# A change to a kernel

A Trainium2 kernel in Tile for eight cores. Each change is traced through the code before it is run; then its result is given, and at the end why.

## The inputs

From the reference program:

~~~python
D_MODEL = 1024
BATCH = 1
SEQ = 1024
DEPTH = 1
D_PLE = 256
RET_HEAD_DIM = 128
RET_WIDTH = D_MODEL // 2
RET_HEADS = RET_WIDTH // RET_HEAD_DIM
RET_CHUNK = 128
RWKV_HEAD_DIM = 64
RWKV_WIDTH = D_MODEL - RET_WIDTH
RWKV_HEADS = RWKV_WIDTH // RWKV_HEAD_DIM
DECAY_LORA = 64
AAA_LORA = 64
GATE_LORA = 128
D_FF = ((8 * D_MODEL + 3 * 256 - 1) // (3 * 256)) * 256
RET_COLS = 4 * RET_WIDTH
RWKV_COLS = 3 * RWKV_WIDTH + DECAY_LORA + AAA_LORA + GATE_LORA
IN_COLS = RET_COLS + RWKV_COLS
NORM_EPS = 1e-6
RET_GN_EPS = 1e-5
RWKV_GN_EPS = 64e-5
kernel_name = "hybrid_retention_rwkv7_parallel_heads"
_first_inputs = setup_float32
_narrow_inputs = setup_float32
~~~

The reference program's inputs, by name, type and shape, before any split over the cores:

~~~text
x: bfloat16 [1, 1024, 1024]
p: bfloat16 [1, 1, 1024, 256]
norm_mix_w: bfloat16 [1, 1024]
w_in: bfloat16 [1, 1024, 3840]
ret_norm_w: bfloat16 [1, 512]
rw_mu: bfloat16 [1, 1792]
rw_w0: bfloat16 [1, 512]
rw_w2: bfloat16 [1, 64, 512]
rw_a0: bfloat16 [1, 512]
rw_a2: bfloat16 [1, 64, 512]
rw_g2: bfloat16 [1, 128, 512]
rw_k_k: bfloat16 [1, 512]
rw_k_a: bfloat16 [1, 512]
rw_r_k: bfloat16 [1, 8, 64]
rw_ln_w: bfloat16 [1, 512]
rw_ln_b: bfloat16 [1, 512]
w_o: bfloat16 [1, 1024, 1024]
norm_ffn_w: bfloat16 [1, 1024]
w_gate: bfloat16 [1, 1024, 2816]
w_up: bfloat16 [1, 1024, 2816]
w_down: bfloat16 [1, 2816, 1024]
norm_ple_w: bfloat16 [1, 1024]
w_ple_gate: bfloat16 [1, 1024, 1024]
w_ple_up: bfloat16 [1, 256, 1024]
final_norm_w: bfloat16 [1024]
~~~

## The kernel

This version passes the check below. Parts that the changes do not touch are left out, as marked.

~~~python
from contextlib import ExitStack
import numpy as np
import ml_dtypes
import concourse.bass as bass
from concourse import mybir
from concourse.libnrt import PhysicalAddress
from concourse.replica_groups import get_dma_mask_from_physical, logical_to_physical_core_id
BF = mybir.dt.bfloat16
F32 = mybir.dt.float32
ALU = mybir.AluOpType
ACT = mybir.ActivationFunctionType
ALL8 = ("core_a", "core_b", "hbm")
GROUPS = [list(range(8))]
LC = 0.5 * float(np.exp(-0.5))
# ... lines 15 to 31 left out
    ident = np.eye(128, dtype=np.float32)
# ... lines 33 to 36 left out
    le = (i[:, None] <= i[None, :]).astype(np.float32)
    gt = (i[:, None] > i[None, :]).astype(np.float32)
    sel1 = np.zeros((128, 64), np.float32)
# ... lines 40 to 47 left out
    pack = np.concatenate([ident, rot, lt, le, gt, sel1, ident64, half, gtc, idc], axis=1).astype(bf)
    pos = np.arange(1024, dtype=np.float64)
    ang = 1.0 / (10000.0 ** np.linspace(0.0, 1.0, 64))
    ph = np.repeat(ang.astype(np.float32), 2)[:, None].astype(np.float64) * pos[None, :]
# ... lines 52 to 58 left out
def kernel(tc, ins, outs):
    nc = tc.nc
    out = outs[0]
    V, S, G, PE, SP = nc.vector, nc.scalar, nc.gpsimd, nc.tensor, nc.sync
    pid = nc.partition_id()
# ... lines 64 to 68 left out
    def mm(o, l, r, start=True, stop=True, skip=False):
        return PE.matmul(o, lhsT=l, rhs=r, start=start, stop=stop, skip_group_check=skip)
    chain = []
    def wdma(o, i, window=2):
# ... lines 73 to 84 left out
    with wpool as wp, pool as kp, ExitStack() as wu_stack, tc.psum_pool(name="ps1", bufs=1) as pp:
        wg = wp.tile([128, 8, 2816], BF, name="wg")
        wo = wp.tile([128, 8, 1024], BF, name="wo")
        pack = kp.tile([128, 898], BF, name="pack")
        xo = kp.tile([128, 1024], BF, name="xo")
        nmr = kp.tile([8, 128], BF, name="nmr")
        vr = kp.tile([25, 128], BF, name="vr")
        vecf = kp.tile([128, 40], F32, name="vecf")
        mixT = [kp.tile([128, 4, 128], BF, name=f"mixT{h}") for h in range(2)]
        up = kp.tile([128, 1024], BF, name="up")
# ... lines 95 to 101 stand in the diff
        lt = pack[:, 256:384]
        le = pack[:, 384:512]
        sel1 = pack[:, 640:704]
        sel0 = pack[:, 704:768]
        half = pack[:, 768:770]
        gtc = pack[:, 770:834]
        idc = pack[:, 834:898]
        SP.dma_start(out=xo[:], in_=ins["x"][0])
        SP.dma_start(out=nmr[:], in_=ins["norm_mix_w"][0].rearrange("(k p) -> k p", p=128))
        SP.dma_start(out=pack[:], in_=pack_d[:, :])
# ... lines 112 to 122 stand in the diff
            rcol = p1.tile([128, 3], F32, name="rcol")
            wa2 = p1.tile([128, 64], BF, name="wa2")
# ... lines 125 to 127 left out
            lnw = p1.tile([128, 64], BF, name="lnw")
            lnb = p1.tile([128, 64], BF, name="lnb")
            rnw = p1.tile([128, 512], BF, name="rnw")
            win = ins["w_in"][0].rearrange("(k p) c -> p k c", p=128)
            V.memset(ones[:], 1.0)
# ... lines 133 to 138 stand in the diff
            def late(o, i):
                d = S.dma_start(out=o, in_=i)
# ... lines 141 to 145 left out
                )
            def twice(n):
# ... lines 148 to 154 stand in the diff
            SP.dma_start(out=twice(2), in_=dup(mu[bass.ds(1024 + pid * 64, 64)].rearrange("(o p) -> o p", o=1)))
            for n, name in ((4, "rw_w0"), (5, "rw_a0"), (6, "rw_k_k"), (7, "rw_k_a")):
# ... lines 157 to 162 left out
            wdma(w4[:, :, 0:64], win[:, :, bass.ds(2048 + pid * 64, 64)])
            wdma(w4[:, :, 64:128], win[:, :, bass.ds(2560 + pid * 64, 64)])
            wdma(w3[:, :, 64:128], win[:, :, bass.ds(3072 + pid * 64, 64)])
            wdma(w3[:, :, 0:64], win[:, :, bass.ds(1024 + pid * 64, 64)])
# ... lines 167 to 173 stand in the diff
            wdma(lnb[:], ins["rw_ln_b"][0:1, :].partition_broadcast(128))
            wdma(rnw[:], ins["ret_norm_w"][0:1, :].partition_broadcast(128))
            wdma(wgate[:], win[:, :, 1536:2048])
            wdma(g2[:], ins["rw_g2"][0])
# ... lines 178 to 183 left out
            wur = ins["w_up"][0].rearrange("(k p) f -> p k f", p=128)
            def wload(dst, src):
                for f0 in range(0, 2816, 512):
                    fn = min(512, 2816 - f0)
                    for k in range(0, 8, 4):
                        wdma(dst[:, k : k + 4, f0 : f0 + fn], src[:, k : k + 4, f0 : f0 + fn])
            wload(wg, wgr)
            wdma(fnw[:], ins["final_norm_w"].rearrange("(o d) -> o d", o=1).partition_broadcast(128))
            if True:
                def bank(n, b, dt=F32, w=512):
                    return pp.tile([128, w], dt, name=n, tag=f"b{b}", bufs=1)
                class Two:
                    def __init__(self, n, b):
                        self.t = [bank(f"{n}_{h}", b + h) for h in range(2)]
                    def __getitem__(self, idx):
                        p, f = idx
# ... lines 200 to 209 stand in the diff
                V.tensor_scalar(xn[:], xo[:], st[:, 2:3], None, op0=ALU.mult)
                pnm = bank("pnm", 1, BF, 40)
                PE.transpose(pnm[:, 0:8], nmr[:], ident[0:8, 0:8])
                V.tensor_copy(vecf[:, 16:24], pnm[:, 0:8])
                pt = bank("ptx", 0, BF, 1024)
                for k in range(8):
                    PE.transpose(pt[:, k * 128 : (k + 1) * 128], xn[:, k * 128 : (k + 1) * 128], ident)
                xnO = p1.tile([128, 8, 128], BF, name="xnO")
                V.tensor_tensor(
                    xnO[:], pt[:].rearrange("p (k t) -> p k t", k=8), vecf[:, 16:24].unsqueeze(2).broadcast_to([128, 8, 128]), op=ALU.mult
# ... lines 220 to 230 stand in the diff
                om = p1.tile([128, 10], F32, name="om")
                V.tensor_scalar(om[:, 0:4], vecf[:, 0:4], -1.0, 1.0, op0=ALU.mult, op1=ALU.add)
                V.tensor_scalar(om[:, 4:6], vecf[:, 4:6], 0.5, None, op0=ALU.mult)
                V.tensor_scalar(om[:, 6:7], vecf[:, 6:7], -1.0, None, op0=ALU.mult)
                V.tensor_scalar(om[:, 7:8], vecf[:, 7:8], 0.5, None, op0=ALU.mult)
# ... lines 236 to 241 stand in the diff
                def fil(n):
                    for _ in range(min(n, len(queue))):
                        queue.pop(0)()
                def proj_one(dst, w, h, k):
                    mm(
                        dst[:].rearrange("p (r t) -> p r t", r=4),
                        w[:, k, 0:128],
                        xnA[:, 1 + 4 * h : 5 + 4 * h, k, :],
                        start=(k == 0),
                        stop=(k == 7),
                    )
                def proj(dst, w, h):
                    for k in range(8):
                        proj_one(dst, w, h, k)
                def wt(n):
                    return p1.tile([128, 512], BF, name=n, tag="s_" + n, bufs=1)
                def c64(n, tag, bufs=2):
                    return p1.tile([128, 8, 64], BF, name=n, tag=tag, bufs=bufs)
                def flat(t):
                    return t[:].rearrange("p c t -> p (c t)")
                def f32(n):
# ... lines 263 to 269 stand in the diff
                kn, sq, at, am, bt, m_, kt, rt, rkk = (wt(n) for n in ("kn", "sq", "at", "am", "bt", "m_", "kt", "rt", "rkk"))
                bb, k2 = am, m_
                ta, Gp, Gi, Gf = (s1(n) for n in ("ta", "Gp", "Gi", "Gf"))
                r_ = p1.tile([128, 512], BF, name="r_")
                k_ = p1.tile([128, 512], BF, name="k_")
                vtok = p1.tile([128, 8, 128], BF, name="vtok")
                Wa = p1.tile([128, 8, 128], BF, name="Wa")
# ... lines 277 to 295 left out
                        rs2 = pm.tile([128, 1024], BF, name="rs" + nm, tag="rp", bufs=5)
# ... lines 297 to 299 left out
                def v_tok():
                    pv = bank("pv", 5, BF, 1024)
                    for c in range(8):
# ... lines 303 to 315 stand in the diff
                    V.tensor_scalar(gdb[:], gd[:], 0.5, 0.5, op0=ALU.mult, op1=ALU.add)
                mats = {}
                def masked(nm, lh, rh, mask):
                    psm = Two("psm" + nm, 6)
                    for c in range(8):
                        H, t0 = where(c)
                        T = slice(t0, t0 + 128)
                        mm(psm[ALLP, c * 128 : (c + 1) * 128], lh[H, T], rh[H, T])
                    dst = p1.tile([128, 8, 128], BF, name=nm + "T", tag="m_" + nm, bufs=1)
                    for g in range(2):
                        G4 = slice(4 * g, 4 * g + 4)
                        mb = mask.unsqueeze(1).broadcast_to([128, 4, 128])
                        if nm == "ak":
                            V.tensor_tensor(dst[:, G4], psm.t[g][:].rearrange("p (c t) -> p c t", c=4), mb, op=ALU.mult)
                        else:
# ... lines 331 to 337 stand in the diff
                    XT12 = c64("XT12", "XT12", 1)
                    G.tensor_copy(XT12[P2], idc[P2].unsqueeze(1).broadcast_to([64, 8, 64]))
                    S.copy(XT12[0:64].rearrange("p c t -> p (c t)"), p21[0:64, :])
                    mats["XT12"] = XT12
                def w_keys():
# ... lines 343 to 356 left out
                def tokens(nm, src):
                    ptt = bank("pt" + nm, 5, BF)
                    for j in range(4):
                        PE.transpose(ptt[:, j * 128 : (j + 1) * 128], src[:, j * 128 : (j + 1) * 128], ident)
                    tk = p1.tile([128, 4, 128], BF, name=nm)
                    S.copy(tk[:].rearrange("p j f -> p (j f)"), ptt[:])
                    mats[nm] = tk
                def where(c):
                    g, j = divmod(c, 4)
                    return slice(64 * g, 64 * g + 64), j * 128
                def block_mm(dst, lh, rh, start=True):
                    for c in range(8):
# ... lines 369 to 388 stand in the diff
                def shift4(s, h):
                    P, H = slice(64 * s, 64 * s + 64), slice(64 * h, 64 * h + 64)
                    hh = (r_, k_)[s]
                    if h == 0:
                        V.tensor_copy(hh[H, 0:1], t4[s][H, 0:1])
                    else:
                        V.scalar_tensor_tensor(hh[H, 0:1], ps4[0][P, 511:512], vecf[P, 0:1], t4[s][H, 0:1], op0=ALU.mult, op1=ALU.add)
                    V.scalar_tensor_tensor(hh[H, 1:512], ps4[h][P, 0:511], vecf[P, 0:1], t4[s][H, 1:512], op0=ALU.mult, op1=ALU.add)
                def lora(h):
# ... lines 398 to 448 stand in the diff
                V.reciprocal(n2[:], n2[:])
                n2c = n2[:].rearrange("p h j -> p (h j)")
                n2b = n2c.unsqueeze(2).broadcast_to([128, 8, 64])
# ... lines 452 to 458 stand in the diff
                        H, t0 = where(c)
# ... lines 460 to 478 stand in the diff
                        B = slice(64 * b, 64 * b + 64)
                        PE.transpose(pxt[B, c * 64 : c * 64 + 64], X[B, c, :], ident[B, B])
                XT = c64("xt0", "XT")
                S.copy(flat(XT), pxt[:])
                for h in range(2):
# ... lines 484 to 490 stand in the diff
                psX, psXT = bank("psX", 2), bank("psXT", 3)
                psT = bank("psT", 4)
                for lev in range(1, 6):
# ... lines 494 to 496 left out
                    if lev < 5:
                        block_mm(psXT, X, XT)
                        XTn = c64(f"xt{lev}", "XT")
                        S.copy(flat(XTn), psXT[:])
                        XT = XTn
# ... lines 502 to 537 stand in the diff
                V.tensor_copy(ph[0:64, 9:10], cmid[64:128, 0:1])
# ... lines 539 to 564 stand in the diff
                yr = p1.tile([128, 8, 64], BF, name="yr", tag="s_Gi", bufs=1)
                rktok = p1.tile([128, 8, 128], BF, name="rktok")
                Rf = p1.tile([128, 8, 64], F32, name="Rf", tag="f", bufs=6)
                Rb = p1.tile([128, 8, 64], BF, name="Rb", tag="s_Gp", bufs=1)
                sm = p1.tile([128, 8, 128], BF, name="sm", tag="m_ak", bufs=1)
                def rope(nm, sc):
# ... lines 571 to 573 left out
                    for h in range(2):
                        T = slice(h * 512, (h + 1) * 512)
# ... lines 576 to 579 left out
                def ret_tokens():
                    pk = bank("pk", 0, BF, 1024)
                    for c in range(8):
                        PE.transpose(pk[:, c * 128 : (c + 1) * 128], qk["k"][:, c * 128 : (c + 1) * 128], ident)
                    S.activation(flat(rktok), pk[:], ACT.Copy, scale=rcol[:, 0:1])
                def ret_update():
                    psU = bank("psU", 4)
                    for c in range(7):
                        mm(psU[:, c * 64 : (c + 1) * 64], rktok[:, c, :], vtok[:, c, 0:64])
                    return psU
                def ret_state(psU, cs):
                    for c in cs:
                        if c == 0:
                            V.tensor_copy(Rf[:, 1, :], psU[:, 0:64])
                        else:
                            V.scalar_tensor_tensor(Rf[:, c + 1, :], Rf[:, c, :], rcol[:, 2:3], psU[:, c * 64 : (c + 1) * 64], op0=ALU.mult, op1=ALU.add)
                def ret_scores():
                    pss = Two("pss", 0)
                    for c in range(8):
                        C = slice(c * 128, (c + 1) * 128)
                        mm(pss[ALLP, C], qk["k"][:, C], qk["q"][:, C])
                    return pss
                def ret_mask(pss, g):
                    G4 = slice(4 * g, 4 * g + 4)
                    V.tensor_tensor(
                        sm[:, G4], pss.t[g][:].rearrange("p (j t) -> p j t", j=4), rmask[:].unsqueeze(1).broadcast_to([128, 4, 128]), op=ALU.mult
                    )
                def ret_out():
                    psR = bank("psR", 5)
                    for c in range(8):
                        O = slice(c * 64, (c + 1) * 64)
                        mm(psR[:, O], sm[:, c, :], vtok[:, c, 0:64], stop=(c == 0))
                        if c > 0:
                            mm(psR[:, O], qk["q"][:, c * 128 : (c + 1) * 128], Rb[:, c, :], start=False)
                    S.activation(flat(yr), psR[:], ACT.Copy, scale=rcol[:, 1:2])
# ... lines 615 to 666 stand in the diff
                def ret_gate_mm():
                    psg = bank("psg", 0)
                    for k in range(8):
                        mm(psg[:], xnO[:, k, :], wgate[:, k, :], start=(k == 0), stop=(k == 7))
                    S.activation(gth[:], psg[:], ACT.Tanh, scale=0.5)
                    return psg
# ... lines 673 to 676 left out
                def rwkv_gate():
                    psg2 = bank("psg2", 5)
                    mm(psg2[:], gdb[:], g2[:])
                    S.copy(gsb[:], psg2[:])
                def ple_up():
# ... lines 682 to 685 left out
                    psu = Two("psu", 0)
                    for h in range(2):
                        for k in range(2):
# ... lines 689 to 696 stand in the diff
                for j in range(4):
                    mm(pn2[:, 2 * j : 2 * j + 2], rkk[:, j * 128 : (j + 1) * 128], rkw[:])
                V.tensor_copy(sb[:], pn2[:, 0:8].rearrange("p (j h) -> p h j", h=2))
# ... lines 700 to 745 stand in the diff
                for n in range(4):
                    bs = p1.tile([128, 6], F32, name=f"br{n}", tag="br", bufs=4)
# ... lines 748 to 762 stand in the diff
                for f in range(8):
                    mm(pxs(f), xo[:, f * 128 : (f + 1) * 128], ident, start=(f % 4 == 0), skip=True)
                def w_out(ks):
# ... lines 766 to 778 stand in the diff
            wdr = ins["w_down"][0].rearrange("(k p) f -> p k f", p=128)
            for k in range(0, 22, 2):
                wdma(wdn[:, k : k + 2], wdr[:, k : k + 2])
# ... lines 782 to 861 left out
            with tc.collective(replica_groups=GROUPS, shared_outs=[wo[:]], sems=1) as cc:
                for arm in tc.SwitchCoreId([mybir.EngineType.Pool]):
# ... lines 864 to 866 left out
                    if rank:
                        mask = get_dma_mask_from_physical(arm.pa.phys, root)
                        cc.remote_dma(wv[:, rank, :], yo[:], remote_sem=cc.sems[0], pid=rpa.pnc, routing_id=rpa.rid, dma_engine_mask=mask)
                    else:
                        cc.wait_entry_barrier(synchronizes=[wo[:]])
# ... lines 872 to 875 left out
                        cc.wait_inc(cc.sems[0], total, acquire=[wo[:]])
            SP.dma_start(out=outv[:, 0, :], in_=yo[:])
            SP.dma_start(out=outv[:, 1:8, :], in_=wv[:, 1:8, :])
~~~

## The check

Each version is built for the chip and then run in the instruction-level simulator with its race detector on. The run must end, and the outputs must be finite and agree with the reference within bounds. A version can fail by a data race, a semaphore race, a deadlock, NaN or inf, wrong values, a read of memory that it has not written, or a refusal by the build. The simulator fills memory that was never written with NaN and refuses most reads of bytes that still belong to an earlier tile. Tile gives a tile its slot at its first write; tiles of one tag take their slots in the order in which the code first writes them, while other ready work may be reordered; a deadlock over slots is found when the kernel is built.

## Change 1, to the kernel above

~~~diff
--- before.py
+++ after.py
@@ -95,7 +95,7 @@
         gsb = kp.tile([128, 512], BF, name="gsb")
         ones = kp.tile([128, 128], BF, name="ones")
         mhalf = kp.tile([128, 8], F32, name="mhalf")
-        eps = kp.tile([128, 2], F32, name="eps")
+        eps = kp.tile([128, 3], F32, name="eps")
         fnw = kp.tile([128, 1024], BF, name="fnw")
         ident = pack[:, 0:128]
         rotm = pack[:, 128:256]
@@ -112,11 +112,12 @@
         mu = ins["rw_mu"][0]
         with tc.sbuf_pool(name="p1", bufs=1) as p1, ExitStack() as pm_stack:
             pm = pm_stack.enter_context(tc.sbuf_pool(name="pm", bufs=1, side="right"))
-            w5 = pm.tile([128, 8, 256], BF, name="w5")
+            w5 = pm.tile([128, 8, 128], BF, name="w5")
             w4 = pm.tile([128, 8, 128], BF, name="w4")
             w3 = pm.tile([128, 8, 128], BF, name="w3")
             wq = pm.tile([128, 8, 128], BF, name="wq")
             wk = pm.tile([128, 8, 128], BF, name="wk")
+            w5g = p1.tile([128, 8, 128], BF, name="w5g")
             wgate = p1.tile([128, 8, 512], BF, name="wgate")
             trig = pm.tile([128, 2048], BF, name="trig")
             rmask = p1.tile([128, 128], BF, name="rmask")
@@ -133,6 +134,7 @@
             V.memset(mhalf[:], -0.5)
             V.memset(eps[:, 0:1], 1e-6)
             V.memset(eps[:, 1:2], 64e-5)
+            V.memset(eps[:, 2:3], 1e-5)
             sq0 = pm.tile([128, 1024], BF, name="sq0", tag="e2", bufs=4)
             st = p1.tile([128, 8], F32, name="st")
             sqi = S.activation(sq0[:], xo[:], ACT.Square, accum_out=st[:, 0:1])
@@ -148,7 +150,7 @@
                 return vr[n : n + 1, :].rearrange("o (h f) -> o h f", h=2)
             def dup(v):
                 return v.unsqueeze(1).broadcast_to([1, 2, 64])
-            wdma(w5[:, :, 0:128], win[:, :, 3584:3712])
+            wdma(w5[:], win[:, :, 3584:3712])
             SP.dma_start(out=vr[1:2, :], in_=mu[1536:1664].rearrange("(o p) -> o p", o=1))
             SP.dma_start(out=vr[3:4, :], in_=mu[1664:1792].rearrange("(o p) -> o p", o=1))
             SP.dma_start(out=twice(0), in_=mu[0:1024].rearrange("(o s w) -> o s w", o=1, s=2)[:, :, bass.ds(pid * 64, 64)])
@@ -167,7 +169,7 @@
             wdma(wq[:], win[:, :, bass.ds((pid // 2) * 128, 128)])
             wdma(wk[:], win[:, :, bass.ds(512 + (pid // 2) * 128, 128)])
             wdma(trig[:], trig_d[:, :])
-            wdma(w5[:, :, 128:256], win[:, :, 3712:3840])
+            wdma(w5g[:], win[:, :, 3712:3840])
             wdma(rmask[:], rmask_d[bass.ds(pid // 2, 1), :, :].rearrange("o p f -> (o p) f"))
             wdma(rcol[:], rcol_d[bass.ds(pid // 2, 1), :, :].rearrange("o p f -> (o p) f"))
             wdma(lnw[:], ins["rw_ln_w"][0:1, :].partition_broadcast(128))
@@ -200,10 +202,6 @@
                         h = f.start // 512
                         return self.t[h][p, f.start - 512 * h : f.stop - 512 * h]
                 ALLP = slice(0, 128)
-                def warm(n):
-                    pwm = bank("pwm", 7)
-                    for _ in range(n):
-                        mm(pwm[:], ident, pack[:, 128:640])
                 V.tensor_scalar(st[:, 1:2], st[:, 0:1], 1.0 / 1024, 1e-6, op0=ALU.mult, op1=ALU.add)
                 G.tensor_tensor(st[:, 2:3], st[:, 1:2], mhalf[:, 0:1], op=ALU.pow)
                 xn = pm.tile([128, 1024], BF, name="xn", tag="e2", bufs=4)
@@ -220,11 +218,19 @@
                 )
                 xnA = pm.tile([128, 9, 8, 128], BF, name="xnA")
                 V.memset(xnA[:, 0, :, :], 0.0)
-                with tc.collective(replica_groups=GROUPS, shared_outs=[xnA[:, 1:9]], sems=1) as cc:
+                lrA = pm.tile([128, 9, 128], BF, name="lrA")
+                V.memset(lrA[:, 0, :], 0.0)
+                lrO = p1.tile([128, 128], BF, name="lrO")
+                plr = bank("plr", 2, F32, 128)
+                for k in range(8):
+                    mm(plr[:], w5[:, k, 0:128], xnO[:, k, :], start=(k == 0), stop=(k == 7))
+                S.copy(lrO[:], plr[:])
+                with tc.collective(replica_groups=GROUPS, shared_outs=[xnA[:, 1:9], lrA[:, 1:9]], sems=2) as cc:
                     inc = cc.remote_dma_broadcast_einops(xnA[:, 1:9], xnO[:], remote_sem=cc.sems[0], repeat="R p k t -> S p R k t")
+                    inc2 = cc.remote_dma_broadcast_einops(lrA[:, 1:9], lrO[:], remote_sem=cc.sems[1], repeat="R p t -> S p R t")
                     cc.wait_inc(cc.sems[0], inc, acquire=[xnA[:, 1:9]])
-                warm(26)
-                pvr = bank("pvr", 2, BF, 40)
+                    cc.wait_inc(cc.sems[1], inc2, acquire=[lrA[:, 1:9]])
+                pvr = bank("pvr", 3, BF, 40)
                 PE.transpose(pvr[:, 0:25], vr[:], ident[0:25, 0:25])
                 V.tensor_copy(vecf[:, 0:9], pvr[:, 0:9])
                 V.tensor_copy(vecf[:, 24:40], pvr[:, 9:25])
@@ -236,6 +242,8 @@
                 V.tensor_scalar(om[:, 8:9], vecf[:, 7:8], -0.5, 1.0, op0=ALU.mult, op1=ALU.add)
                 rkw = p1.tile([128, 2], BF, name="rkw")
                 V.tensor_scalar(rkw[:], half, vecf[:, 8:9], None, op0=ALU.mult)
+                prevc = p1.tile([128, 8], BF, name="prevc")
+                V.tensor_copy(prevc[:].unsqueeze(1), xnA[:, bass.ds(pid, 1), :, 127])
                 manual = ExitStack()
                 manual.enter_context(tc.manual_schedule(engines={mybir.EngineType.PE, mybir.EngineType.Activation, mybir.EngineType.DVE}))
                 queue = []
@@ -263,7 +271,7 @@
                     return p1.tile([128, 512], F32, name=n, tag="f", bufs=6)
                 def s1(n):
                     return p1.tile([128, 512], BF, name=n, tag="s_" + n, bufs=1)
-                t5 = pm.tile([128, 1024], F32, name="t5", tag="t3", bufs=1)
+                t5 = pm.tile([128, 1024], BF, name="t5", tag="e2", bufs=4)
                 h5 = pm.tile([128, 1024], BF, name="h5", tag="e2", bufs=4)
                 t3 = pm.tile([128, 1024], F32, name="t3", tag="t3", bufs=1)
                 vT = pm.tile([128, 1024], BF, name="vT", tag="e2", bufs=4)
@@ -303,13 +311,11 @@
                         PE.transpose(pv[:, c * 128 : (c + 1) * 128], vT[:, c * 128 : (c + 1) * 128], ident)
                     S.copy(flat(vtok), pv[:])
                 def gd_gate():
-                    prevc = p1.tile([128, 8], BF, name="prevc")
-                    V.tensor_copy(prevc[:].unsqueeze(1), xnA[:, bass.ds(pid, 1), :, 127])
                     psd = bank("psd", 4, F32, 132)
                     for k in range(8):
-                        mm(psd[:, 1:129], w5[:, k, 128:256], xnO[:, k, :], start=(k == 0), stop=(k == 7))
+                        mm(psd[:, 1:129], w5g[:, k, :], xnO[:, k, :], start=(k == 0), stop=(k == 7))
                     for k in range(8):
-                        mm(psd[:, 0:1], w5[:, k, 128:256], prevc[:, k : k + 1], start=(k == 0), stop=(k == 7))
+                        mm(psd[:, 0:1], w5g[:, k, :], prevc[:, k : k + 1], start=(k == 0), stop=(k == 7))
                     S.activation(gd[:], psd[:, 1:129], ACT.Copy, scale=om[:, 3:4])
                     V.scalar_tensor_tensor(gd[:], psd[:, 0:128], vecf[:, 3:4], gd[:], op0=ALU.mult, op1=ALU.add)
                     S.activation(gd[:], gd[:], ACT.Tanh, scale=0.5)
@@ -331,7 +337,7 @@
                             S.copy(dst[:, G4].rearrange("p c t -> p (c t)"), psm.t[g][:])
                             G.tensor_tensor(dst[:, G4], dst[:, G4], mb, op=ALU.mult)
                     mats[nm] = dst
-                def low_block():
+                def low_block(X21):
                     p21 = bank("p21", 5, BF)
                     for c in range(8):
                         PE.transpose(p21[0:64, c * 64 : c * 64 + 64], X21[P2, c, :], ident[P2, P2])
@@ -369,20 +375,16 @@
                         for b in range(2):
                             B = slice(64 * b, 64 * b + 64)
                             mm(dst[B, c * 64 : c * 64 + 64], lh[B, c, :], rh[B, c, :], start=start, skip=not start)
-                ps5 = [bank(f"ps5{h}", h) for h in range(2)]
                 ps4 = [bank(f"ps4{h}", 2 + h) for h in range(2)]
                 t4 = [f32("t4r"), f32("t4k")]
-                def shift5(h):
-                    C = slice(h * 512, (h + 1) * 512)
-                    S.activation(t5[:, C], ps5[h][:], ACT.Copy, scale=om[:, 1:2])
-                    if h == 0:
-                        V.tensor_copy(h5[:, 0:1], t5[:, 0:1])
-                    else:
-                        V.scalar_tensor_tensor(h5[:, 512:513], ps5[0][:, 511:512], vecf[:, 1:2], t5[:, 512:513], op0=ALU.mult, op1=ALU.add)
-                    V.scalar_tensor_tensor(
-                        h5[:, h * 512 + 1 : h * 512 + 512], ps5[h][:, 0:511], vecf[:, 1:2], t5[:, h * 512 + 1 : h * 512 + 512], op0=ALU.mult, op1=ALU.add
-                    )
-                    S.activation(h5[0:64, C], h5[0:64, C], ACT.Tanh)
+                lrf = lrA[:].rearrange("p r t -> p (r t)")
+                def shift5():
+                    V.tensor_scalar(t5[:], lrf[:, 128:1152], om[:, 1:2], None, op0=ALU.mult)
+                    V.tensor_scalar(h5[:], lrf[:, 127:1151], vecf[:, 1:2], None, op0=ALU.mult)
+                    V.tensor_tensor(h5[:], h5[:], t5[:], op=ALU.add)
+                    for h in range(2):
+                        C = slice(h * 512, (h + 1) * 512)
+                        S.activation(h5[0:64, C], h5[0:64, C], ACT.Tanh)
                 def scale4(s, h):
                     P, H = slice(64 * s, 64 * s + 64), slice(64 * h, 64 * h + 64)
                     S.activation(t4[s][H, :], ps4[h][P, :], ACT.Copy, scale=om[P, 0:1])
@@ -398,51 +400,46 @@
                     H = slice(64 * h, 64 * h + 64)
                     mm(psz[H, :], wa2[0:64, :], h5[0:64, h * 512 : (h + 1) * 512])
                     mm(psa[H, :], wa2[64:128, :], h5[64:128, h * 512 : (h + 1) * 512])
-                proj(ps5[0], w5, 0)
-                proj(ps5[1], w5, 1)
-                shift5(0)
-                proj(ps4[0], w4, 0)
-                shift5(1)
-                scale4(1, 0)
-                shift4(1, 0)
+                shift5()
                 psz = bank("psz", 4)
                 psa = bank("psa", 5)
-                for k in range(8):
-                    if k == 3:
-                        lora(0)
-                        lora(1)
-                    proj_one(ps4[1], w4, 1, k)
+                proj(ps4[0], w4, 0)
+                lora(0)
+                lora(1)
+                proj(ps4[1], w4, 1)
                 thz = f32("thz")
                 S.activation(thz[:], psz[:], ACT.Tanh, scale=0.5, bias=om[:, 4:5])
                 S.activation(ta[:], psa[:], ACT.Tanh, scale=0.5, bias=om[:, 5:6])
                 gcum, gc, ngp = f32("gcum"), f32("gc"), f32("ngp")
                 gv = gcum[:].rearrange("p (j t) -> p j t", j=4)
                 cmid = p1.tile([128, 5], F32, name="cmid")
+                scale4(1, 0)
                 V.tensor_tensor_scan(gcum[:], thz[:], onesf[:].broadcast_to([128, 512]), 0.0, op0=ALU.add, op1=ALU.add)
                 V.tensor_copy(cmid[:, 0:4].unsqueeze(2), gv[:, :, 63:64])
                 V.tensor_tensor(gc[:].rearrange("p (j t) -> p j t", j=4), gv, cmid[:, 0:4].unsqueeze(2).broadcast_to([128, 4, 128]), op=ALU.subtract)
+                V.scalar_tensor_tensor(ngp[:], thz[:], 1.0, gc[:], op0=ALU.add, op1=ALU.subtract)
+                shift4(1, 0)
                 scale4(1, 1)
-                scale4(0, 0)
+                S.activation(Gi[:], gc[:], ACT.Exp, scale=LC)
+                S.activation(Gp[:], ngp[:], ACT.Exp, scale=LC)
                 shift4(1, 1)
-                S.activation(Gi[:], gc[:], ACT.Exp, scale=LC)
-                V.scalar_tensor_tensor(ngp[:], thz[:], 1.0, gc[:], op0=ALU.add, op1=ALU.subtract)
-                S.activation(Gp[:], ngp[:], ACT.Exp, scale=LC)
+                G.tensor_scalar(am[:], ta[:], -0.5, -0.5, op0=ALU.mult, op1=ALU.add)
                 S.activation(sq[:], k_[:], ACT.Square, scale=om[:, 6:7])
-                scale4(0, 1)
-                G.tensor_scalar(am[:], ta[:], -0.5, -0.5, op0=ALU.mult, op1=ALU.add)
                 V.tensor_scalar(kn[:], k_[:], om[:, 6:7], None, op0=ALU.mult)
                 V.tensor_tensor(bb[:], kn[:], am[:], op=ALU.mult)
                 V.tensor_tensor(bt[:], bb[:], Gi[:], op=ALU.mult)
                 V.tensor_tensor(at[:], kn[:], Gp[:], op=ALU.mult)
-                shift4(0, 0)
-                shift4(0, 1)
-                V.tensor_scalar(m_[:], ta[:], om[:, 7:8], om[:, 8:9], op0=ALU.mult, op1=ALU.add)
-                V.tensor_tensor(k2[:], k_[:], m_[:], op=ALU.mult)
+                scale4(0, 0)
+                scale4(0, 1)
                 S.activation(Gf[:], gc[:], ACT.Exp, scale=-LC)
                 ps3 = [bank(f"ps3{h}", 6 + h) for h in range(2)]
                 for h in range(2):
                     proj(ps3[h], w3, h)
-                pn = bank("pn", 0, F32, 16)
+                k_items = [lambda h=h, k=k: q_proj("k", wk, h, k) for h in range(2) for k in range(8)]
+                q_items = [lambda h=h, k=k: q_proj("q", wq, h, k) for h in range(2) for k in range(8)]
+                queue += k_items + q_items
+                fil(3)
+                pn = bank("pn", 1, F32, 16)
                 for j in range(4):
                     mm(pn[:, 2 * j : 2 * j + 2], sq[:, j * 128 : (j + 1) * 128], half)
                 V.tensor_scalar(n2[:], pn[:, 0:8].rearrange("p (j h) -> p h j", h=2), 1e-24, None, op0=ALU.max)
@@ -452,7 +449,6 @@
                 V.tensor_tensor(M2[:], gtc.unsqueeze(1).broadcast_to([128, 8, 64]), n2b, op=ALU.mult)
                 P2 = slice(64, 128)
                 X = c64("x0", "X")
-                X21 = c64("X21", "X21", 1)
                 psx = [bank(f"psx{g}", 4 + g) for g in range(2)]
                 for g in range(2):
                     for c in range(4 * g, 4 * g + 4):
@@ -460,19 +456,10 @@
                         for b in range(2):
                             T = slice(t0 + 64 * b, t0 + 64 * b + 64)
                             mm(psx[g][64 * b : 64 * b + 64, (c % 4) * 64 : (c % 4) * 64 + 64], at[H, T], bt[H, T])
-                    for c in range(4 * g, 4 * g + 4):
-                        H, t0 = where(c)
-                        mm(psx[g][P2, 256 + (c % 4) * 64 : 320 + (c % 4) * 64], at[H, t0 + 64 : t0 + 128], bt[H, t0 : t0 + 64])
                 for g in range(2):
                     G4 = slice(4 * g, 4 * g + 4)
                     V.tensor_tensor(X[:, G4], psx[g][:, 0:256].rearrange("p (c t) -> p c t", c=4), M2[:, G4], op=ALU.mult)
-                for g in range(2):
-                    G4 = slice(4 * g, 4 * g + 4)
-                    V.tensor_tensor(X21[P2, G4], psx[g][P2, 256:512].rearrange("p (c t) -> p c t", c=4), n2b[P2, G4], op=ALU.mult)
-                k_items = [lambda h=h, k=k: q_proj("k", wk, h, k) for h in range(2) for k in range(8)]
-                q_items = [lambda h=h, k=k: q_proj("q", wq, h, k) for h in range(2) for k in range(8)]
-                queue += k_items + q_items
-                fil(5)
+                fil(8)
                 pxt = bank("pxt", 5, BF)
                 for c in range(8):
                     for b in range(2):
@@ -484,7 +471,8 @@
                     C = slice(h * 512, h * 512 + 512)
                     S.activation(t3[64:128, C], ps3[h][64:128, :], ACT.Copy, scale=om[64:128, 2:3])
                     S.copy(vT[0:64, C], ps3[h][0:64, :])
-                V.tensor_tensor(kt[:], k2[:], Gi[:], op=ALU.mult)
+                shift4(0, 0)
+                shift4(0, 1)
                 TT = c64("tt0", "TT")
                 V.tensor_tensor(TT[:], XT[:], idc.unsqueeze(1).broadcast_to([128, 8, 64]), op=ALU.add)
                 fil(3)
@@ -502,36 +490,49 @@
                     X = Xn
                     if lev == 1:
                         mm(psT[:], ident, flat(TT), skip=True)
+                        fil(2)
+                        V.tensor_scalar(m_[:], ta[:], om[:, 7:8], om[:, 8:9], op0=ALU.mult, op1=ALU.add)
+                        V.tensor_tensor(k2[:], k_[:], m_[:], op=ALU.mult)
+                        V.tensor_tensor(kt[:], k2[:], Gi[:], op=ALU.mult)
+                        w_keys()
+                    elif lev == 2:
                         fil(3)
                         V.tensor_copy(vT[P2, 0:1], t3[P2, 0:1])
                         V.scalar_tensor_tensor(vT[P2, 512:513], ps3[0][P2, 511:512], vecf[P2, 2:3], t3[P2, 512:513], op0=ALU.mult, op1=ALU.add)
                         for h in range(2):
                             C = slice(h * 512 + 1, h * 512 + 512)
                             V.scalar_tensor_tensor(vT[P2, C], ps3[h][P2, 0:511], vecf[P2, 2:3], t3[P2, C], op0=ALU.mult, op1=ALU.add)
-                        w_keys()
-                    elif lev == 2:
-                        fil(3)
                         masked("ak", kt, at, lt)
                     elif lev == 3:
+                        fil(2)
                         v_tok()
-                        fil(4)
+                        fil(3)
                     elif lev == 4:
-                        low_block()
-                        fil(3)
+                        X21 = c64("X21", "X21", 1)
+                        ps21 = [bank(f"ps21{g}", 6 + g, F32, 256) for g in range(2)]
+                        for c in range(8):
+                            H, t0 = where(c)
+                            mm(ps21[c // 4][P2, (c % 4) * 64 : (c % 4) * 64 + 64], at[H, t0 + 64 : t0 + 128], bt[H, t0 : t0 + 64])
+                        for g in range(2):
+                            G4 = slice(4 * g, 4 * g + 4)
+                            V.tensor_tensor(X21[P2, G4], ps21[g][P2, :].rearrange("p (c t) -> p c t", c=4), n2b[P2, G4], op=ALU.mult)
+                        fil(2)
                         w_values()
+                        fil(2)
                     else:
                         V.tensor_tensor(rt[:], r_[:], Gf[:], op=ALU.mult)
                         G.tensor_tensor(rkk[:], r_[:], k2[:], op=ALU.mult)
+                        low_block(X21)
                         masked("rb", bt, rt, le)
                         fil(3)
+                    if lev == 5:
+                        fil(len(queue))
                     block_mm(psT, X, TT, start=False)
                     TT = c64(f"tt{lev}", "TT")
                     (V.tensor_copy if lev % 2 else S.copy)(flat(TT), psT[:])
                 tokens("bk", bt)
-                masked("rk", kt, rt, le)
-                tokens("kk", kt)
                 XT12 = mats["XT12"]
-                rbT, rkT, btok, ktok = mats["rb"], mats["rk"], mats["bk"], mats["kk"]
+                rbT, btok = mats["rb"], mats["bk"]
                 ph = p1.tile([64, 12], F32, name="ph")
                 V.tensor_tensor(ph[0:64, 0:3], cmid[0:64, 1:4], cmid[0:64, 0:3], op=ALU.subtract)
                 V.tensor_tensor(ph[0:64, 8:9], gcum[0:64, 511:512], cmid[0:64, 3:4], op=ALU.subtract)
@@ -539,26 +540,6 @@
                 V.tensor_tensor(ph[0:64, 3:4], ph[0:64, 8:9], ph[0:64, 9:10], op=ALU.add)
                 V.tensor_tensor(ph[0:64, 4:7], cmid[64:128, 1:4], cmid[64:128, 0:3], op=ALU.subtract)
                 S.activation(ph[0:64, 0:7], ph[0:64, 0:7], ACT.Exp, scale=-LC)
-                W = Wa
-                R2 = p1.tile([128, 8, 128], BF, name="R2")
-                L1, L2 = slice(0, 64), slice(64, 128)
-                pw = Two("pw", 2)
-                def split_copy(dst, src, P):
-                    V.tensor_copy(dst[P, 0:4, :].rearrange("p c f -> p (c f)"), src[P, 0:512])
-                    S.copy(dst[P, 4:8, :].rearrange("p c f -> p (c f)"), src[P, 512:1024])
-                for c in range(8):
-                    mm(pw[L1, c * 128 : (c + 1) * 128], TT[L1, c, :], W[L1, c, :])
-                split_copy(W, pw, L1)
-                fil(3)
-                pw2 = Two("pw2", 6)
-                for c in range(8):
-                    mm(pw2[L2, c * 128 : (c + 1) * 128], XT12[:, c, :], W[:, c, :])
-                split_copy(R2, pw2, L2)
-                fil(4)
-                for c in range(8):
-                    mm(pw[L2, c * 128 : (c + 1) * 128], TT[L2, c, :], R2[L2, c, :])
-                split_copy(W, pw, L2)
-                fil(len(queue))
                 qk = {}
                 wu_box = []
                 yra = p1.tile([128, 8, 64], BF, name="yra")
@@ -615,52 +596,6 @@
                     with tc.collective(replica_groups=GROUPS, shared_outs=[yra[:]], sems=1) as cc:
                         inc = cc.remote_dma_broadcast_einops(yra[:], yr[:], remote_sem=cc.sems[0], rearrange="R p S f -> S p R f")
                         cc.wait_inc(cc.sems[0], inc, acquire=[yra[:]])
-                HT = p1.tile([64, 8, 128], BF, name="HT")
-                MT = p1.tile([64, 8, 64], BF, name="MT", tag="s_Gf", bufs=1)
-                psM = bank("psM", 5)
-                for c in range(8):
-                    g, j = divmod(c, 4)
-                    mm(psM[0:64, c * 64 : (c + 1) * 64], W[:, c, 0:64], btok[:, j, 64 * g : 64 * g + 64], stop=False)
-                    mm(psM[0:64, c * 64 : (c + 1) * 64], sel0, sel0, start=False)
-                V.tensor_copy(MT[:].rearrange("p c f -> p (c f)"), psM[0:64, :])
-                psS, psY = bank("psS", 2), bank("psY", 3)
-                for c in range(8):
-                    g, j = divmod(c, 4)
-                    O = slice(c * 64, (c + 1) * 64)
-                    mm(psS[0:64, O], btok[:, j, 64 * g : 64 * g + 64], W[:, c, 64:128], start=(c == 0), skip=True)
-                    mm(psS[0:64, O], ktok[:, j, 64 * g : 64 * g + 64], vtok[:, c, 64:128], start=False, skip=True)
-                psH = Two("psH", 6)
-                for g in range(2):
-                    mm(psH.t[g][0:64, :], sel1 if g else sel0, rt[:], skip=True)
-                    for c in range(4 * g, 4 * g + 4):
-                        mm(psH[L1, c * 128 : (c + 1) * 128], W[:, c, 0:64], rbT[:, c, :], start=False, skip=True)
-                    S.copy(HT[:, 4 * g : 4 * g + 4, :].rearrange("p j t -> p (j t)"), psH.t[g][0:64, :])
-                for c in range(8):
-                    O = slice(c * 64, (c + 1) * 64)
-                    mm(psY[:, O], rbT[:, c, :], W[:, c, 64:128], start=(c == 0), skip=True)
-                    mm(psY[:, O], rkT[:, c, :], vtok[:, c, 64:128], start=False, skip=True)
-                mv = p1.tile([128, 8, 2], F32, name="mv")
-                ysb = p1.tile([128, 8, 64], BF, name="ysb", tag="s_am", bufs=1)
-                rs = p1.tile([128, 8], F32, name="rs")
-                def stats(c):
-                    bs = p1.tile([128, 6], F32, name=f"bs{c}", tag="bs", bufs=4)
-                    V.bn_stats(bs[:], psY[:, c * 64 : (c + 1) * 64])
-                    V.bn_aggr(mv[:, c, :], bs[:])
-                def normalise(g):
-                    Q = slice(4 * g, 4 * g + 4)
-                    S.activation(rs[:, Q], mv[:, Q, 1], ACT.Sqrt, bias=eps[:, 1:2])
-                    V.reciprocal(rs[:, Q], rs[:, Q])
-                    for c in range(4 * g, 4 * g + 4):
-                        V.tensor_scalar(ysb[:, c, :], psY[:, c * 64 : (c + 1) * 64], mv[:, c, 0:1], rs[:, c : c + 1], op0=ALU.subtract, op1=ALU.mult)
-                    V.tensor_tensor(ysb[:, Q], ysb[:, Q], lnw[:].unsqueeze(1).broadcast_to([128, 4, 64]), op=ALU.mult)
-                    V.tensor_tensor(ysb[:, Q], ysb[:, Q], bv[:, Q], op=ALU.add)
-                def step(c):
-                    O = slice(c * 64, (c + 1) * 64)
-                    Sc = p1.tile([64, 64], BF, name=f"S{c}", tag="Sc", bufs=3)
-                    V.tensor_scalar(Sc[:], psS[0:64, (c - 1) * 64 : c * 64], ph[0:64, c - 1 : c], None, op0=ALU.mult)
-                    if c < 7:
-                        mm(psS[0:64, O], MT[:, c, :], Sc[:], start=False, skip=True)
-                    mm(psY[:, O], HT[:, c, :], Sc[:], start=False, skip=True)
                 gw = p1.tile([128, 512], BF, name="gw", tag="s_sq", bufs=1)
                 gth = p1.tile([128, 512], BF, name="gth", tag="s_kn", bufs=1)
                 pT = p1.tile([128, 256], BF, name="pT")
@@ -689,8 +624,83 @@
                             mm(psu.t[h][:], pT[:, k * 128 : (k + 1) * 128], wpu[:, k, h * 512 : (h + 1) * 512], start=(k == 0), stop=(k == 1))
                     for h in range(2):
                         S.copy(up[:, h * 512 : h * 512 + 512], psu.t[h][:])
-                gd_gate()
+                W = Wa
+                R2 = p1.tile([128, 8, 128], BF, name="R2", tag="m_ak", bufs=1)
+                L1, L2 = slice(0, 64), slice(64, 128)
+                pw = Two("pw", 2)
+                def split_copy(dst, src, P):
+                    V.tensor_copy(dst[P, 0:4, :].rearrange("p c f -> p (c f)"), src[P, 0:512])
+                    S.copy(dst[P, 4:8, :].rearrange("p c f -> p (c f)"), src[P, 512:1024])
+                for c in range(8):
+                    mm(pw[L1, c * 128 : (c + 1) * 128], TT[L1, c, :], W[L1, c, :])
+                split_copy(W, pw, L1)
+                masked("rk", kt, rt, le)
+                rkT = mats["rk"]
                 rope("k", 128.0**-0.5)
+                pw2 = Two("pw2", 6)
+                for c in range(8):
+                    mm(pw2[L2, c * 128 : (c + 1) * 128], XT12[:, c, :], W[:, c, :])
+                split_copy(R2, pw2, L2)
+                fil(len(queue))
+                tokens("kk", kt)
+                ktok = mats["kk"]
+                for c in range(8):
+                    mm(pw[L2, c * 128 : (c + 1) * 128], TT[L2, c, :], R2[L2, c, :])
+                split_copy(W, pw, L2)
+                rope("q", 1.0)
+                pm_stack.close()
+                wup = wu_stack.enter_context(tc.sbuf_pool(name="wupool", bufs=1, side="right", reuse_waits="tile"))
+                wu = wup.tile([128, 8, 2816], BF, name="wu")
+                wload(wu, wur)
+                wu_box.append(wu)
+                HT = p1.tile([64, 8, 128], BF, name="HT")
+                MT = p1.tile([64, 8, 64], BF, name="MT", tag="s_Gf", bufs=1)
+                psM = bank("psM", 5)
+                for c in range(8):
+                    g, j = divmod(c, 4)
+                    mm(psM[0:64, c * 64 : (c + 1) * 64], W[:, c, 0:64], btok[:, j, 64 * g : 64 * g + 64], stop=False)
+                    mm(psM[0:64, c * 64 : (c + 1) * 64], sel0, sel0, start=False)
+                V.tensor_copy(MT[:].rearrange("p c f -> p (c f)"), psM[0:64, :])
+                psS, psY = bank("psS", 2), bank("psY", 3)
+                for c in range(8):
+                    g, j = divmod(c, 4)
+                    O = slice(c * 64, (c + 1) * 64)
+                    mm(psS[0:64, O], btok[:, j, 64 * g : 64 * g + 64], W[:, c, 64:128], start=(c == 0), skip=True)
+                    mm(psS[0:64, O], ktok[:, j, 64 * g : 64 * g + 64], vtok[:, c, 64:128], start=False, skip=True)
+                psH = Two("psH", 6)
+                for g in range(2):
+                    mm(psH.t[g][0:64, :], sel1 if g else sel0, rt[:], skip=True)
+                    for c in range(4 * g, 4 * g + 4):
+                        mm(psH[L1, c * 128 : (c + 1) * 128], W[:, c, 0:64], rbT[:, c, :], start=False, skip=True)
+                S.copy(HT[:, 0:4, :].rearrange("p j t -> p (j t)"), psH.t[0][0:64, :])
+                ret_tokens()
+                S.copy(HT[:, 4:8, :].rearrange("p j t -> p (j t)"), psH.t[1][0:64, :])
+                for c in range(8):
+                    O = slice(c * 64, (c + 1) * 64)
+                    mm(psY[:, O], rbT[:, c, :], W[:, c, 64:128], start=(c == 0), skip=True)
+                    mm(psY[:, O], rkT[:, c, :], vtok[:, c, 64:128], start=False, skip=True)
+                mv = p1.tile([128, 8, 2], F32, name="mv")
+                ysb = p1.tile([128, 8, 64], BF, name="ysb", tag="s_am", bufs=1)
+                rs = p1.tile([128, 8], F32, name="rs")
+                def stats(c):
+                    bs = p1.tile([128, 6], F32, name=f"bs{c}", tag="bs", bufs=4)
+                    V.bn_stats(bs[:], psY[:, c * 64 : (c + 1) * 64])
+                    V.bn_aggr(mv[:, c, :], bs[:])
+                def normalise(g):
+                    Q = slice(4 * g, 4 * g + 4)
+                    S.activation(rs[:, Q], mv[:, Q, 1], ACT.Sqrt, bias=eps[:, 1:2])
+                    V.reciprocal(rs[:, Q], rs[:, Q])
+                    for c in range(4 * g, 4 * g + 4):
+                        V.tensor_scalar(ysb[:, c, :], psY[:, c * 64 : (c + 1) * 64], mv[:, c, 0:1], rs[:, c : c + 1], op0=ALU.subtract, op1=ALU.mult)
+                    V.tensor_tensor(ysb[:, Q], ysb[:, Q], lnw[:].unsqueeze(1).broadcast_to([128, 4, 64]), op=ALU.mult)
+                    V.tensor_tensor(ysb[:, Q], ysb[:, Q], bv[:, Q], op=ALU.add)
+                def step(c):
+                    O = slice(c * 64, (c + 1) * 64)
+                    Sc = p1.tile([64, 64], BF, name=f"S{c}", tag="Sc", bufs=3)
+                    V.tensor_scalar(Sc[:], psS[0:64, (c - 1) * 64 : c * 64], ph[0:64, c - 1 : c], None, op0=ALU.mult)
+                    if c < 7:
+                        mm(psS[0:64, O], MT[:, c, :], Sc[:], start=False, skip=True)
+                    mm(psY[:, O], HT[:, c, :], Sc[:], start=False, skip=True)
                 step(1)
                 pn2 = bank("pn2", 5, F32, 16)
                 sb = p1.tile([128, 2, 4], F32, name="sb")
@@ -700,46 +710,40 @@
                 bv = p1.tile([128, 8, 64], BF, name="bv", tag="s_ta", bufs=1)
                 G.tensor_tensor(bv[:], vtok[:, :, 64:128], sb[:].rearrange("p h j -> p (h j)").unsqueeze(2).broadcast_to([128, 8, 64]), op=ALU.mult)
                 G.tensor_tensor(bv[:], bv[:], lnb[:].unsqueeze(1).broadcast_to([128, 8, 64]), op=ALU.add)
+                psU = ret_update()
+                step(2)
                 stats(0)
-                step(2)
-                rope("q", 1.0)
-                pm_stack.close()
-                wup = wu_stack.enter_context(tc.sbuf_pool(name="wupool", bufs=1, side="right", reuse_waits="tile"))
-                wu = wup.tile([128, 8, 2816], BF, name="wu")
-                wload(wu, wur)
-                wu_box.append(wu)
+                ret_state(psU, range(0, 2))
+                pss = ret_scores()
+                step(3)
                 stats(1)
-                step(3)
-                ret_tokens()
+                ret_state(psU, range(2, 4))
+                step(4)
+                ret_mask(pss, 0)
                 stats(2)
-                step(4)
+                step(5)
                 stats(3)
-                pss = ret_scores()
-                psU = ret_update()
-                step(5)
-                ret_mask(pss, 0)
-                ret_state(psU, range(0, 3))
+                ret_state(psU, range(4, 7))
+                S.copy(Rb[:, 1:8, :], Rf[:, 1:8, :])
+                psg = ret_gate_mm()
                 step(6)
                 ret_mask(pss, 1)
-                ret_state(psU, range(3, 7))
-                S.copy(Rb[:, 1:8, :], Rf[:, 1:8, :])
+                stats(4)
                 step(7)
-                stats(4)
+                ret_out()
                 stats(5)
                 stats(6)
                 stats(7)
-                psg = ret_gate_mm()
+                gd_gate()
                 ret_gate(psg)
-                ret_out()
                 normalise(0)
                 normalise(1)
-                rwkv_gate()
-                ple_up()
-                manual.close()
                 yw = p1.tile([128, 8, 64], BF, name="yw", tag="s_m_", bufs=1)
                 with tc.collective(replica_groups=GROUPS, shared_outs=[yw[:]], sems=1) as cc:
                     inc = cc.remote_dma_broadcast_einops(yw[:], ysb[:], remote_sem=cc.sems[0], rearrange="R p S f -> S p R f")
                     cc.wait_inc(cc.sems[0], inc, acquire=[yw[:]])
+                rwkv_gate()
+                ple_up()
                 yv = yra[:].rearrange("p (n e) f -> p n (e f)", n=4)
                 mr = p1.tile([128, 512], BF, name="mr", tag="s_kt", bufs=1)
                 mvr = p1.tile([128, 4, 2], F32, name="mvr")
@@ -748,15 +752,15 @@
                     V.bn_stats(bs[:], yv[:, n, :])
                     V.bn_aggr(mvr[:, n, :], bs[:])
                 rsr = p1.tile([128, 4], F32, name="rsr")
-                V.tensor_scalar(rsr[:], mvr[:, :, 1], 1e-5, None, op0=ALU.add)
-                G.tensor_tensor(rsr[:], rsr[:], mhalf[:, 0:4], op=ALU.pow)
+                S.activation(rsr[:], mvr[:, :, 1], ACT.Sqrt, bias=eps[:, 2:3])
+                V.reciprocal(rsr[:], rsr[:])
                 for n in range(4):
                     V.tensor_scalar(mr[:, n * 128 : (n + 1) * 128], yv[:, n, :], mvr[:, n, 0:1], rsr[:, n : n + 1], op0=ALU.subtract, op1=ALU.mult)
                 V.tensor_tensor(mr[:], mr[:], gw[:], op=ALU.mult)
                 pmr = bank("pmr", 5, BF)
                 for n in range(4):
                     PE.transpose(pmr[:, n * 128 : (n + 1) * 128], mr[:, n * 128 : (n + 1) * 128], ident)
-                V.tensor_copy(mixT[0][:].rearrange("p n t -> p (n t)"), pmr[:])
+                S.copy(mixT[0][:].rearrange("p n t -> p (n t)"), pmr[:])
                 px = [bank(f"px{b}", 6 + b) for b in range(2)]
                 def pxs(f):
                     return px[f // 4][:, (f % 4) * 128 : (f % 4) * 128 + 128]
@@ -766,13 +770,15 @@
                     for k in ks:
                         for f in range(8):
                             mm(pxs(f), wo[:, k, f * 128 : (f + 1) * 128], mixT[k // 4][:, k % 4, :], start=False, skip=True)
-                w_out(range(4))
+                w_out(range(2))
                 mw = p1.tile([128, 512], BF, name="mw", tag="s_bt", bufs=1)
                 V.tensor_tensor(mw[:], yw[:].rearrange("p r f -> p (r f)"), gsb[:], op=ALU.mult)
                 pmw = bank("pmw", 4, BF)
                 for n in range(4):
                     PE.transpose(pmw[:, n * 128 : (n + 1) * 128], mw[:, n * 128 : (n + 1) * 128], ident)
                 V.tensor_copy(mixT[1][:].rearrange("p n t -> p (n t)"), pmw[:])
+                w_out(range(2, 4))
+                manual.close()
         with tc.sbuf_pool(name="p2", bufs=1, reuse_waits="tile") as p2:
             wdn = p2.tile([128, 22, 1024], BF, name="wdn")
             wpg = p2.tile([128, 8, 1024], BF, name="wpg")
~~~

### Trace

**1. The diff in order.**
- `eps` grows to `[128, 3]`; column 2 is set to 1e-5.
- `w5` is halved to `[128, 8, 128]` in `pm`; new `w5g` in `p1` takes columns 3712:3840.
- `warm` (bank 7) goes.
- New `lrA` `[128, 9, 128]` in `pm`, `lrO` in `p1`, `plr` in bank 2; the first collective gets a second semaphore; `pvr` moves to bank 3.
- `prevc` is computed before the manual region.
- `t5` becomes BF, tag `e2`; `shift5` works from `lrA`; the `ps5` banks 0 and 1 go.
- `scale4`/`shift4`, `pn` (bank 1), `kt`, `vT`, X21 (`ps21`, banks 6 and 7), `low_block(X21)` and the `fil` counts move.
- The W solve, `rk`, `kk`, the ropes and `pm_stack.close()` are reordered; `R2` takes tag `m_ak`.
- Retention, statistics, `gd_gate`, the `yw` collective, the gates, `w_out` and `manual.close()` are reordered; `rsr` uses Sqrt and reciprocal.

**2. Low-rank projection.** `mm(plr[:], w5[:, k, 0:128], xnO[:, k, :], ...)` has K = 128, M = 128, N = 128 and 512 bytes of bank 2, over k = 0..7 with start at 0 and stop at 7. The DMA slice 3584:3712 has 128 columns, matching `w5[:]`. `S.copy(lrO[:], plr[:])` reads PSUM and writes SBUF, legal for ScalarE. `ps4[0]` next takes bank 2, after that copy in code.

**3. The collective.** Can one wait be met by the other transfer? The xnA broadcast raises `cc.sems[0]` and the lrA one `cc.sems[1]`; each `wait_inc` takes its own count (`inc`, `inc2`) and acquires its own buffer. The Trainium skill's DMA page warns about two DMAs in flight on one semaphore; here there are two. The pattern `R p t -> S p R t` fills 8 blocks of 128 tokens in `lrA[:, 1:9]`, and block 0 is zeroed by `V.memset(lrA[:, 0, :], 0.0)`, disjoint from the remote writes. The suspicion falls to the separate semaphores.

**4. The shift.** `lrf` has 1152 columns. Token 0 reads current 128 and previous 127, the last zero column of block 0. Token 512 reads 640 and 639. Token 1023 reads 1151 and 1150. The result is `om[:,1]*x + mu*prev`, the formula of the removed code. The odd start 127 is byte 254, a multiple of 2, so it is legal for bf16. The in-place add uses equal addresses, so no shifted overlap arises. The extra bf16 roundings come before a tanh or a small projection whose old input `h5` was already bf16; the effect should be modest.

**5. Tag `e2`, four slots.** Printed first writes run sq0, xn, t5, h5, vT. The fifth, vT, takes sq0's slot; sq0 is only the dump of the Square. No printed late reader holds it.

**6. Tag `f`, six slots.** First writes now run thz, t4k, gcum, gc, ngp, t4r: exactly six. `Rf` is seventh and takes thz's slot; thz was last read by `ngp`, far earlier. Closed.

**7. Shift order.** `shift4(1,0)` follows `scale4(1,0)`, and `shift4(1,1)` follows `scale4(1,1)`; `sq` and `kn` read `k_` after both. `shift4(0,0)` and `(0,1)` now come after `pxt`. Do they keep banks 2 and 3 beyond psX's first write? That write is in the loop at lev 1, after both shifts. `r_` is first used at lev 5.

**8. Queue and banks 0 and 1.** The queue has 32 items. Printed fills: 3, 8 (11), 3 (14), lev 1 two (16), lev 2 three (19), lev 3 five (24), lev 4 four (28), lev 5 three (31), then the rest. `q_proj`'s bank lines are left out. `pn` in bank 1 is written and read between items 3 and 4, while item index 3 is still h = 0; if the bank follows h it is clear. The hidden line is not guessed at.

**9. Banks 6 and 7.** `ps3` is last read by the `vT` writes, now at lev 2, ahead of `masked("ak")`. `w_keys()` now precedes those reads at lev 1; its bank is in left-out lines, so nothing printed gives a conflict. `ps21` is written at lev 4 after ak's psm was read. M = 64 lands on partitions 64..127, and `X21[P2, G4]` reads exactly that range. `low_block(X21)` follows at lev 5, and XT12 is used only in `pw2`, later. rb, rk, pw2 and psH follow one another, each read out before the next first write.

**10. `R2` on `m_ak`.** Order: akT, R2, sm. The printed lines after `w_values()` show no reader of akT. R2 is written and read only on `L2`, with its last read in the `pw[L2]` matmuls; sm starts at `ret_mask(pss, 0)`. All are `[128, 8, 128]` BF. No cycle.

**11. Early `pm_stack.close()`.** Which later code reads `pm`? `gd_gate` is now after it and reads `w5g`, `xnO` and `prevc`, all in `p1`, with `prevc` copied from xnA after its acquire. `vT` was consumed by `v_tok` at lev 3, and wq, wk and trig by the completed queue and ropes. `qk` was already read after the close by `ret_tokens`. The allocation of `gd` is left out; no printed line puts it in `pm`.

**12. Other reused tags.** `ta` is last read by `m_` at lev 1, before bv. Gi ends at `kt`, before yr. Gf ends at `rt`, before MT. k2 ends at rkk, before yw. kt ends at `tokens("kk")`, before mr. bt ends before mw. All earlier in code.

**13. Retention interleave.** `psU` holds bank 4 through `ret_state(psU, range(4, 7))`; `psd` follows in `gd_gate`. `psg` takes bank 0 after `ret_mask(pss, 0)`, while `pss.t[1]` stays in bank 1 until `ret_mask(pss, 1)`. `Rf[:, 1..7]` is filled by c = 0..6 before the `Rb` copy, and `ret_out` comes after both masks. `pn2` leaves bank 5 through `sb` before psR; psR is read out before psg2, and psg2 before pmr. ple_up's `psu` takes bank 0 after `ret_gate(psg)`.

**14. Recurrence.** `step(2)` precedes `stats(2)`, `step(4)` precedes `stats(4)`, and `step(7)` precedes `stats(7)`. The splits of psH and HT copy both halves before `step(1)`. psS and psY keep their single `start=(c == 0)`; no other start enters banks 2 or 3 while psS and psY are in use.

**15. Tail.** `eps[:, 2:3]` is written by VectorE at the top. Sqrt then reciprocal equals the former power -0.5, and it is the form that the Trainium skill's ScalarE page advises. `w_out(range(2))` plus `range(2, 4)` cover the same four k; `mixT[0]` is written before both. The yra collective precedes yw on every core, and ysb depends on neither wait, so no cycle appears.

**16. Space.** `p1` gains 2048 + 256 and loses R2's 2048; `pm` loses 2048 and gains 2304. Growth is about 512 bytes, and the full total cannot be formed from the printed lines.

**17. Weighing.** No printed line leads to a fault. The riskiest new access is the `lrf[:, 127:1151]` read after a remote write, closed by `cc.wait_inc(cc.sems[1], inc2, acquire=[lrA[:, 1:9]])` and the memset of block 0. The residual risk is in the left-out banks of `w_keys` and `q_proj` and in the small space growth. A pass is forecast.

Verdict before the run: it passes the check (chance of passing: 83 in 100).

### Result

The version passed the check.

## Why change 1 passed

A near version deadlocked:

~~~text
concourse.bass_interp.DeadlockException: Deadlock detected!
Tile psX_441 (needed by I-444, InstMatmult from kernel.py::70) is waiting for a slot of tag 'b2' of pool 'ps1' (bufs=1); all of that tag's slots are held by ps40_290.
If the tiles on a line above must be live at the same time, raise bufs= for their tag or give some of them another tag.
Core 0, ins I-445, InstMatmult from kernel.py::70 deadlocked waiting for instruction I-444, InstMatmult from kernel.py::70 to start in instruction I-445
Core 0, ins I-446, InstMatmult from kernel.py::70 deadlocked waiting for instruction I-444, InstMatmult from kernel.py::70 to start in instruction I-446
~~~

From that version to this one:

~~~diff
--- before.py
+++ after.py
@@ -472,6 +472,6 @@
                     S.activation(t3[64:128, C], ps3[h][64:128, :], ACT.Copy, scale=om[64:128, 2:3])
                     S.copy(vT[0:64, C], ps3[h][0:64, :])
-                V.tensor_scalar(m_[:], ta[:], om[:, 7:8], om[:, 8:9], op0=ALU.mult, op1=ALU.add)
-                V.tensor_tensor(k2[:], k_[:], m_[:], op=ALU.mult)
+                shift4(0, 0)
+                shift4(0, 1)
                 TT = c64("tt0", "TT")
                 V.tensor_tensor(TT[:], XT[:], idc.unsqueeze(1).broadcast_to([128, 8, 64]), op=ALU.add)
@@ -492,6 +492,7 @@
                         mm(psT[:], ident, flat(TT), skip=True)
                         fil(2)
+                        V.tensor_scalar(m_[:], ta[:], om[:, 7:8], om[:, 8:9], op0=ALU.mult, op1=ALU.add)
+                        V.tensor_tensor(k2[:], k_[:], m_[:], op=ALU.mult)
                         V.tensor_tensor(kt[:], k2[:], Gi[:], op=ALU.mult)
-                        shift4(0, 0)
                         w_keys()
                     elif lev == 2:
@@ -507,5 +508,4 @@
                         v_tok()
                         fil(3)
-                        shift4(0, 1)
                     elif lev == 4:
                         X21 = c64("X21", "X21", 1)
@@ -526,4 +526,6 @@
                         masked("rb", bt, rt, le)
                         fil(3)
+                    if lev == 5:
+                        fil(len(queue))
                     block_mm(psT, X, TT, start=False)
                     TT = c64(f"tt{lev}", "TT")
~~~

The version could most easily have broken at bank 2. `ps4[0]` and `psX` share tag `b2`, which has `bufs=1`, so psX's first matmul needs every reader of ps40 to have finished.

The last such readers are `shift4(0, 0)` and `shift4(0, 1)`. With h = 1 the latter reads `ps4[0][P, 511:512]`, and it also reads `ps4[1]` in bank 3, which `psXT` takes. Here both stand before the loop `for lev in range(1, 6)`, so VectorE finishes them without needing any psX result.

The near version called `shift4(0, 0)` inside lev 1 and `shift4(0, 1)` at lev 3. Its message says psX waits for `b2`, held by ps40_290. PE, ACT and DVE are under `tc.manual_schedule`, so the written order binds. At lev 1 VectorE copies `TT` from `psT`; that copy needs `block_mm(psT, ...)`, which PE has queued behind psX. `shift4(0, 1)` stands behind that copy on VectorE, so ps40 could never be released. I-445 and I-446 are likely later matmuls of the same queue. The rule of slots comes from the message and the check's description.

On a chip. No chip run of this version is shown, and a pass in the simulator leaves that open.

The trace in hindsight. The forecast was right. Step 7 decided it: it asked whether the shifts keep banks 2 and 3 beyond psX's first write, and placed both shifts ahead of it. The near run confirms that this was the live risk. That the first psX matmul falls inside lev 1 rests on left-out lines, and the message fits it.

Step 15 is false in "it is the form that the Trainium skill's ScalarE page advises": that page gives reciprocal followed by a Sqrt ACTIVATE, while the code does Sqrt, then reciprocal. The value is the same in exact arithmetic.

Step 9 is misworded in "`X21[P2, G4]` reads exactly that range": `X21[P2, G4]` is the destination, and the read is of `ps21[g][P2, :]`. Step 17 named the `lrf` read as riskiest, not bank 2. Steps 8, 9 and 11 rested partly on left-out lines (the banks of `q_proj` and `w_keys`, the pool of `gd`); the pass settles these for the checker.

To carry over. When reads of a single-slot PSUM tile are moved later under a manual schedule, check that the last read still precedes, on its own engine, anything that needs the results of the next tile of that tag.
